# A change to a kernel

A Trainium2 kernel in Tile for eight cores. Each change is traced through the code before it is run; then its result is given, and at the end why.

## The inputs

From the reference program:

~~~python
D_MODEL = 1024
BATCH = 1
SEQ = 1024
DEPTH = 1
D_SSM = 1024
D_ATTN = 1024
D_MIX = D_SSM + D_ATTN
SSM_HEAD_DIM = 64
SSM_HEADS = D_SSM // SSM_HEAD_DIM
SSM_GROUPS = 2
SSM_HPG = SSM_HEADS // SSM_GROUPS
D_STATE = 128
D_CONV = 5
CHUNK = 128
CONV_CH = D_SSM + 2 * SSM_GROUPS * D_STATE
ATTN_HEAD_DIM = 64
ATTN_HEADS = D_ATTN // ATTN_HEAD_DIM
KV_HEADS = 4
Q_PER_KV = ATTN_HEADS // KV_HEADS
WINDOW = 128
BLK = 128
NUM_BUCKETS = 32
MAX_DISTANCE = 128
MAX_EXACT = 8
EPS = 1e-6
NEG_INF = -1e30
PROJ_SIZES = [
    D_SSM,
    CONV_CH,
    2 * SSM_HEADS,
    ATTN_HEADS * ATTN_HEAD_DIM,
    KV_HEADS * ATTN_HEAD_DIM,
    KV_HEADS * ATTN_HEAD_DIM,
    D_ATTN,
]
D_PROJ = int(sum(PROJ_SIZES))
PROJ_SPLITS = [int(s) for s in np.cumsum(PROJ_SIZES)[:-1]]
kernel_name = "hymba_ssd_swa_bidir_layer"
_drawn_inputs = setup_float32
def setup_float32(seed: int = 0) -> dict:
    key = jax.random.key(0)
    ks = jax.random.split(key, 16)
    f32 = jnp.float32
    x = jax.random.normal(ks[0], (BATCH, SEQ, D_MODEL), f32)
    norm_in_g = 1.0 + 0.02 * jax.random.normal(ks[1], (D_MODEL,), f32)
    w_in = jax.random.normal(ks[2], (D_MODEL, D_PROJ), f32) * D_MODEL ** -0.5
    conv_w = jax.random.normal(ks[3], (D_CONV, CONV_CH), f32) * D_CONV ** -0.5
    conv_b = 0.02 * jax.random.normal(ks[4], (CONV_CH,), f32)
    dt0 = jnp.exp(jax.random.uniform(ks[5], (2, SSM_HEADS), f32,
                                     math.log(1e-3), math.log(1e-1)))
    dt_bias = dt0 + jnp.log(-jnp.expm1(-dt0))
    a_log = jnp.log(jax.random.uniform(ks[6], (2, SSM_HEADS), f32, 1.0, 16.0))
    d_skip = 1.0 + 0.1 * jax.random.normal(ks[7], (SSM_HEADS,), f32)
    ssd_norm_g = 1.0 + 0.02 * jax.random.normal(ks[8], (D_SSM,), f32)
    rel_bias = 0.1 * jax.random.normal(ks[9], (NUM_BUCKETS, ATTN_HEADS), f32)
    sink = 0.5 * jax.random.normal(ks[10], (ATTN_HEADS,), f32)
    attn_norm_g = 1.0 + 0.02 * jax.random.normal(ks[11], (D_ATTN,), f32)
    w_out = jax.random.normal(ks[12], (DEPTH, D_MIX, D_MODEL), f32) * D_MIX ** -0.5
    final_norm_g = 1.0 + 0.02 * jax.random.normal(ks[13], (D_MODEL,), f32)
    return {"x": x, "norm_in_g": norm_in_g, "w_in": w_in, "conv_w": conv_w,
            "conv_b": conv_b, "dt_bias": dt_bias, "a_log": a_log, "d_skip": d_skip,
            "ssd_norm_g": ssd_norm_g, "rel_bias": rel_bias, "sink": sink,
            "attn_norm_g": attn_norm_g, "w_out": w_out, "final_norm_g": final_norm_g}
def setup_float32(seed=0):
    import zlib
    import numpy as np
    out = dict(_drawn_inputs(seed))
    spreads = {}
    factors = {'conv_b': 3.514,
     'ssd_norm_g': 6.181,
     'sink': 8.0,
     'attn_norm_g': 5.653,
     'final_norm_g': 2.738}
    for name, (base, spread) in spreads.items():
        noise = np.random.default_rng([zlib.crc32(name.encode()), seed]).standard_normal(out[name].shape)
        drawn = base * np.exp(spread * noise) if base else spread * noise
        out[name] = __import__('jax').numpy.asarray(drawn.astype(out[name].dtype))
    for name, factor in factors.items():
        out[name] = (out[name] * factor).astype(out[name].dtype)
    return out
def setup_inputs():
    return {k: jnp.asarray(v).astype(jnp.bfloat16) for k, v in setup_float32(0).items()}
~~~

## The kernel

This version passes the check below.

~~~python
import math
import numpy as np
import ml_dtypes
from concourse import mybir
import concourse.bass as bass
from concourse.replica_groups import get_cc_xor_peer_info
BF = mybir.dt.bfloat16
F32 = mybir.dt.float32
ACT = mybir.ActivationFunctionType
ALU = mybir.AluOpType
AX = mybir.AxisListType
ET = mybir.EngineType
GROUPS = [list(range(8))]
EPS = 1e-6
_dbg = None
def dump(name, ap):
    if _dbg is not None:
        _dbg(name, ap)
def input_shard_spec():
    return {"x": (None, ("core_a", "core_b", "hbm"), None)}
def _consts():
    t = np.arange(128)
    eye = np.eye(128)
    ule = (t[:, None] <= t[None, :]).astype(np.float32)
    uge = (t[:, None] >= t[None, :]).astype(np.float32)
    sgt = (t[:, None] > t[None, :]).astype(np.float32)
    slt = (t[:, None] < t[None, :]).astype(np.float32)
    ones = np.ones((128, 128), np.float32)
    j = np.arange(512)
    rel = j - 255
    half = 16
    n = np.abs(rel)
    nf = np.maximum(n, 1).astype(np.float32)
    large = 8 + (np.log(nf / np.float32(8)) / np.float32(math.log(16.0)) * np.float32(8)).astype(np.int32)
    large = np.minimum(large, half - 1)
    bucket = (rel > 0).astype(np.int32) * half + np.where(n < 8, n, large)
    oh = np.zeros((128, 512), np.float32)
    inw = n <= 128
    oh[bucket[inw], j[inw]] = 1.0
    oh[32, ~inw] = -1e30
    oh = np.concatenate([oh[:, 510::-1], oh[:, 511:]], axis=1)
    return np.concatenate([eye, ule, uge, sgt, slt, ones, oh], axis=1).astype(ml_dtypes.bfloat16)
def kernel(tc, ins, outs):
    nc = tc.nc
    out = outs[0]
    V, S, P, T = nc.vector, nc.scalar, nc.gpsimd, nc.tensor
    cst_d = nc.inline_tensor(_consts(), name="cst_tab")
    vd = nc.dram_tensor("vd_scratch", [16, 512], BF)
    x = ins["x"]
    w_in = ins["w_in"]
    w_out = ins["w_out"]
    def peer(logical, node, x):
        q = get_cc_xor_peer_info(logical, x, node_id_4=node)
        return dict(pid=q.peer_pid, routing_id=q.peer_routing_id, dma_engine_mask=q.peer_dma_mask)
    def ndma(logical, node, x):
        return bin(peer(logical, node, x)["dma_engine_mask"]).count("1")
    def ring_send(cc, recv, to_next, to_prev):
        for arm in tc.SwitchCoreId([ET.Pool], n=256):
            r = arm.logical % 8
            if r < 7:
                cc.remote_dma(to_next[0], to_next[1], remote_sem=recv, **peer(arm.logical, arm.node_id_4, r ^ (r + 1)))
            if r > 0:
                cc.remote_dma(to_prev[0], to_prev[1], remote_sem=recv, **peer(arm.logical, arm.node_id_4, r ^ (r - 1)))
    def ring_wait(cc, recv, acquire):
        for arm in tc.SwitchCoreId([ET.Pool], n=256):
            r = arm.logical % 8
            n = 0
            for o in (r - 1, r + 1):
                if 0 <= o < 8:
                    n += ndma(arm.logical ^ r ^ o, arm.node_id_4, r ^ o)
            cc.wait_inc(recv, n, acquire=acquire)
    with tc.sbuf_pool(name="sb", bufs=1) as sb, tc.psum_pool(name="ps", bufs=1) as ps, \
            tc.manual_schedule(engines={ET.PE, ET.DVE, ET.Activation, ET.Pool, ET.SP}):
        SHARE = {"gr0": "cwr", "gr1": "oht", "every": "dg", "Wo0": "Wbc", "Wo1": "Wxs0", "Wo2": "Wxs1", "Wo3": "Wq0", "Sf": "af", "Sb": "ab",
                 "snd2": "Wkv", "yd": "E", "oat": "xhn",
                 "mine": "xn1", "res": "Wz0", "fin": "Wz1", "car": "Wkv", "carb": "xhn2", "gfin": "xs", "gas": "xn1", "th0": "xpre", "th1": "Wq1"}
        def st(shape, dt, name):
            return sb.tile(shape, dt, name=name, tag=SHARE.get(name, name))
        def pa(name, shape=(128, 512), dt=F32):
            return ps.tile(list(shape), dt, name=name, tag="A", bufs=6)
        def pt(name, shape=(128, 1024), dt=BF):
            return ps.tile(list(shape), dt, name=name, tag="T", bufs=2)
        def evac(out_ap, in_ap, eng):
            if eng == "V":
                V.tensor_copy(out=out_ap, in_=in_ap)
            else:
                S.activation(out_ap, in_ap, ACT.Copy)
        def after(inst, dep, why):
            tc.add_manual_dep(inst.ins, dep.ins.name,
                              mybir.DependencyInfo(mybir.DependencyClass.Sync, mybir.DependencyReason.DATA), reason=why)
        chain = []
        def big(eng, **kw):
            d = eng.dma_start(**kw)
            if len(chain) >= 4:
                after(d, chain[-4], "load window")
            chain.append(d)
            return d
        def wload(name, c0, n):
            t = st([128, 8, n], BF, name)
            for hh in range(4):
                big(nc.sync, out=t[:, hh * 2:(hh + 1) * 2, :],
                    in_=w_in[hh * 256:(hh + 1) * 256, c0:c0 + n].rearrange("(k p) c -> p k c", p=128))
            return t
        cst = st([128, 768], BF, "cst")
        oht = st([33, 512], BF, "oht")
        rb = st([33, 16], BF, "rb")
        cwr = st([6, 1536], BF, "cwr")
        cbr = st([1, 1024], BF, "cbr")
        gin = st([8, 128], BF, "gin")
        gsm = st([16, 128], BF, "gsm")
        small = st([128, 96], BF, "small")
        cst32 = st([128, 4], F32, "cst32")
        P.memset(cst32[:, 0:1], EPS)
        P.memset(cst32[:, 1:2], 1.0)
        P.memset(cst32[:, 2:3], 4.0 * EPS)
        P.memset(cst32[:, 3:4], -0.5)
        NHALF = cst32[:, 3:4]
        P.memset(rb[:], 1.0)
        EPSC = cst32[:, 0:1]
        ONE32 = cst32[:, 1:2]
        xh = st([4, 1024], BF, "xh")
        V.memset(xh[:], 0.0)
        knb = st([128, 2, 512], BF, "knb")
        V.memset(knb[:], 0.0)
        X1 = st([128, 1024], BF, "x1")
        nc.sync.dma_start(out=X1[:], in_=x[0, :, :])
        nc.scalar.dma_start(out=gin[:], in_=ins["norm_in_g"][:].rearrange("(k p) -> k p", p=128))
        nc.sync.dma_start(out=cst[:], in_=cst_d[:, 0:768])
        nc.scalar.dma_start(out=cwr[0:5, :], in_=ins["conv_w"][:, :])
        nc.scalar.dma_start(out=cwr[5:6, :], in_=ins["conv_b"][:].unsqueeze(0))
        S.preload_act_table_set("natural_log_exp_and_others")
        I = cst[:, 0:128]
        ULE = cst[:, 128:256]
        UGE = cst[:, 256:384]
        SGT = cst[:, 384:512]
        SLT = cst[:, 512:640]
        ONES = cst[:, 640:768]
        Wbc = wload("Wbc", 2048, 544)
        nc.sync.dma_start(out=small[:, 32:64], in_=ins["a_log"][:, :].flatten().partition_broadcast(128))
        nc.sync.dma_start(out=small[:, 0:32], in_=ins["dt_bias"][:, :].flatten().partition_broadcast(128))
        Wkv = wload("Wkv", 3616, 512)
        nc.sync.dma_start(out=oht[:], in_=cst_d[0:33, 768:1280])
        nc.sync.dma_start(out=rb[0:32, :], in_=ins["rel_bias"][:, :])
        nc.sync.dma_start(out=cbr[:], in_=ins["conv_b"][0:1024].unsqueeze(0))
        Wxs = [wload("Wxs0", 1024, 512)]
        nc.sync.dma_start(out=small[:, 64:80], in_=ins["d_skip"][:].partition_broadcast(128))
        nc.sync.dma_start(out=small[:, 80:96], in_=ins["sink"][:].partition_broadcast(128))
        nc.sync.dma_start(out=gsm[0:8, :], in_=ins["ssd_norm_g"][:].rearrange("(k p) -> k p", p=128))
        nc.sync.dma_start(out=gsm[8:16, :], in_=ins["attn_norm_g"][:].rearrange("(k p) -> k p", p=128))
        Wxs.append(wload("Wxs1", 1536, 512))
        Wq = [wload("Wq0", 2592, 512)]
        biasT = st([128, 16, 384], BF, "biasT")
        kpad = st([128, 3, 4, 128], BF, "kpad")
        V.memset(kpad[:], 0.0)
        negA = st([128, 32], F32, "negA")
        def rstd_of(dst, ss, n):
            S.activation(dst, ss, ACT.Ln, scale=1.0 / n, bias=EPSC)
            S.activation(dst, dst, ACT.Exp, scale=-0.5)
        junk = st([128, 1024], BF, "junk")
        def normed(src, n, tag):
            ss = st([n, 1], F32, "ss" + tag)
            rs = st([n, 1], F32, "rs" + tag)
            S.activation(junk[0:n, :], src[:], ACT.Square, accum_out=ss[:])
            S.activation(rs[:], ss[:], ACT.Ln, scale=1.0 / 1024, bias=EPSC[0:n])
            S.activation(rs[:], rs[:], ACT.Exp, scale=-0.5)
            return rs
        ss1 = st([128, 2], F32, "ss1")
        rs1 = st([128, 1], F32, "rs1")
        S.activation(junk[:, 0:512], X1[:, 0:512], ACT.Square, accum_out=ss1[:, 0:1])
        V.tensor_tensor_reduce(out=junk[:, 512:1024], in0=X1[:, 512:1024], in1=X1[:, 512:1024], scale=1.0, scalar=0.0,
                               op0=ALU.mult, op1=ALU.add, accum_out=ss1[:, 1:2])
        V.tensor_scalar(out=ss1[:, 1:2], in0=ss1[:, 1:2], scalar1=1.0 / 1024, scalar2=EPS, op0=ALU.mult, op1=ALU.add)
        S.activation(rs1[:], ss1[:, 0:1], ACT.Ln, scale=1.0 / 1024, bias=ss1[:, 1:2])
        S.activation(rs1[:], rs1[:], ACT.Exp, scale=-0.5)
        xn1 = st([128, 1024], BF, "xn1")
        for i in range(2):
            V.tensor_scalar(out=xn1[:, i * 512:(i + 1) * 512], in0=X1[:, i * 512:(i + 1) * 512], scalar1=rs1[:], scalar2=None, op0=ALU.mult)
        warm = pa("warm")
        for i in range(2):
            T.matmul(warm[:], I, cst[:, 0:512], start=True, stop=True)
        gip = pa("gip", (128, 8))
        T.matmul(gip[:], gin[:], cst[0:8, 0:8], start=True, stop=True)
        gI = st([128, 8], F32, "gI")
        V.tensor_copy(out=gI[:], in_=gip[:])
        tp1 = pt("tpx1")
        for k in range(8):
            T.transpose(tp1[:, k * 128:(k + 1) * 128], xn1[:, k * 128:(k + 1) * 128], I)
        cps = pa("cps", (128, 72))
        for t in range(12):
            T.matmul(cps[:, t * 6:(t + 1) * 6], cwr[:, t * 128:(t + 1) * 128], cst[0:6, 0:6], start=True, stop=True)
        cw = st([128, 12, 6], F32, "cw")
        dg = st([128, 12, 5, 128], BF, "dg")
        def diag(t, eng):
            if eng == "P":
                P.tensor_tensor(out=dg[:, t, :, :], in0=I.unsqueeze(1).to_broadcast([128, 5, 128]),
                                in1=cw[:, t, 0:5].unsqueeze(2).to_broadcast([128, 5, 128]), op=ALU.mult)
                return
            for k in range(5):
                if eng == "V":
                    V.tensor_scalar(out=dg[:, t, k, :], in0=I, scalar1=cw[:, t, k:k + 1], scalar2=None, op0=ALU.mult)
                else:
                    S.activation(dg[:, t, k, :], I, ACT.Copy, scale=cw[:, t, k:k + 1])
        OWN = slice(2, 130)
        HAL = slice(0, 132)
        edge = st([128, 2], F32, "edge")
        for arm in tc.SwitchCoreId([ET.Pool], n=256):
            r = arm.logical % 8
            P.memset(edge[:, 0:1], 1e30 if r == 0 else 0.0)
            P.memset(edge[:, 1:2], 1e30 if r == 7 else 0.0)
        hT = st([128, 8, 132], BF, "hT")
        rcv = st([128, 8, 264], BF, "rcv")
        cm = tc.collective(replica_groups=GROUPS, shared_outs=[xh[:], knb[:], rcv[:]], sems=3)
        cc = cm.__enter__()
        xrecv, krecv, recv = cc.sems
        ring_send(cc, xrecv, (xh[0:2, :], X1[126:128, :]), (xh[2:4, :], X1[0:2, :]))
        ring_wait(cc, xrecv, [xh[:]])
        tpv = tp1[:].rearrange("p (k s) -> p k s", k=8)
        for k in (0, 4):
            V.tensor_tensor(out=hT[:, k:k + 4, 2:130], in0=tpv[:, k:k + 4, :], in1=gI[:, k:k + 4].unsqueeze(2).to_broadcast([128, 4, 128]), op=ALU.mult)
        V.tensor_copy(out=cw[:].rearrange("p a b -> p (a b)"), in_=cps[:])
        for t in (10, 11):
            diag(t, "P")
        xhn = st([4, 1024], BF, "xhn")
        rsh = normed(xh, 4, "h")
        V.tensor_scalar(out=xhn[:], in0=xh[:], scalar1=rsh[:], scalar2=None, op0=ALU.mult)
        S.activation(negA[:], small[:, 32:64], ACT.Exp)
        dps = pa("dps", (128, 32))
        for k in range(8):
            T.matmul(dps[:], hT[:, k, OWN], Wbc[:, k, 512:544], start=(k == 0), stop=(k == 7))
        tph = pt("tph", (128, 32))
        for k in range(8):
            T.transpose(tph[:, k * 4:(k + 1) * 4], xhn[:, k * 128:(k + 1) * 128], I[0:4, 0:4])
        tphv = tph[:].rearrange("p (k s) -> p k s", k=8)
        for c0, c1, d0 in ((0, 2, 0), (2, 4, 130)):
            V.tensor_tensor(out=hT[:, :, d0:d0 + 2], in0=tphv[:, :, c0:c1], in1=gI[:].unsqueeze(2).to_broadcast([128, 8, 2]), op=ALU.mult)
        u = st([128, 32], F32, "u")
        V.tensor_tensor(out=u[:], in0=dps[:], in1=small[:, 0:32], op=ALU.add)
        nu = st([128, 32], F32, "nu")
        V.scalar_tensor_tensor(out=nu[:], in0=u[:], scalar=-1.0, in1=u[:], op0=ALU.mult, op1=ALU.min)
        eu = st([128, 32], F32, "eu")
        S.activation(eu[:], nu[:], ACT.Exp)
        lu = st([128, 32], F32, "lu")
        S.activation(lu[:], eu[:], ACT.Ln, bias=ONE32)
        diag(8, "V")
        dt = st([128, 32], F32, "dt")
        V.scalar_tensor_tensor(out=dt[:], in0=u[:], scalar=0.0, in1=lu[:], op0=ALU.max, op1=ALU.add)
        a = st([128, 32], BF, "a")
        V.scalar_tensor_tensor(out=a[:], in0=dt[:], scalar=-1.0, in1=negA[:], op0=ALU.mult, op1=ALU.mult)
        xpre = st([128, 12, 132], BF, "xpre")
        def proj_pre(tiles, wt, c0, eng):
            pp = pa("pp_pre", (128, 3 * 132))
            n = len(tiles)
            for i, t in enumerate(tiles):
                for k in range(8):
                    T.matmul(pp[:, i * 132:(i + 1) * 132], wt[:, k, c0 + i * 128:c0 + (i + 1) * 128], hT[:, k, HAL],
                             start=(k == 0), stop=(k == 7))
            evac(xpre[:, tiles[0]:tiles[0] + n, :].rearrange("p a b -> p (a b)"), pp[:, 0:n * 132], eng)
        bc = st([128, 4, 128], BF, "bc")
        def conv_bc(i):
            pc = pa("pc", (128, 128))
            for k in range(5):
                T.matmul(pc[:], dg[:, 8 + i, k, :], xpre[:, 8 + i, k:k + 128], start=(k == 0), stop=(k == 4))
            S.activation(bc[:, i, :], pc[:], ACT.Silu, bias=cw[:, 8 + i, 5:6])
        xs = st([128, 1024], BF, "xs")
        def conv_xs(hf):
            pc = pa("pcx")
            T.matmul(pc[:], ONES[0:1, :], cbr[:, hf * 512:(hf + 1) * 512], start=True, stop=False)
            for t in range(4):
                for k in range(5):
                    T.matmul(pc[:, t * 128:(t + 1) * 128], xpre[:, hf * 4 + t, k:k + 128], dg[:, hf * 4 + t, k, :],
                             start=False, stop=(k == 4 and t == 3))
            S.activation(xs[:, hf * 512:(hf + 1) * 512], pc[:], ACT.Silu)
        proj_pre([8, 9], Wbc, 0, "V")
        diag(9, "V")
        proj_pre([10, 11], Wbc, 256, "V")
        cps2 = pa("cps2", (128, 96))
        T.matmul(cps2[:, 0:16], ULE, a[:, 0:16], start=True, stop=True)
        T.matmul(cps2[:, 16:32], UGE, a[:, 16:32], start=True, stop=True)
        T.matmul(cps2[:, 32:64], ONES, a[:], start=True, stop=True)
        T.matmul(cps2[:, 64:80], SGT, a[:, 0:16], start=True, stop=True)
        T.matmul(cps2[:, 80:96], SLT, a[:, 16:32], start=True, stop=True)
        kvs = st([128, 512], BF, "kvs")
        kp = pa("kp", (128, 256))
        for hf in range(2):
            for k in range(8):
                T.matmul(kp[:, hf * 128:(hf + 1) * 128], Wkv[:, k, hf * 128:(hf + 1) * 128], hT[:, k, OWN], start=(k == 0), stop=(k == 7))
        evac(kvs[:, 0:256], kp[:], "S")
        vp = pa("vp", (128, 256))
        for k in range(8):
            T.matmul(vp[:], hT[:, k, OWN], Wkv[:, k, 256:512], start=(k == 0), stop=(k == 7))
        evac(kvs[:, 256:512], vp[:], "S")
        diag(4, "V")
        for t in (0, 1, 2, 3):
            diag(t, "P")
        ring_send(cc, krecv, (knb[:, 0, :], kvs[:]), (knb[:, 1, :], kvs[:]))
        ecs = st([128, 96], F32, "ecs")
        S.activation(ecs[:], cps2[:], ACT.Exp)
        S.preload_act_table_set("silu_and_others")
        af = st([128, 16, 128], BF, "af")
        ab = st([128, 16, 128], BF, "ab")
        def bc128(o, c, m, q, eng):
            hs = slice(q * 8, (q + 1) * 8)
            eng.tensor_tensor(out=o[:, hs, :], in0=a[:, c + q * 8:c + (q + 1) * 8].unsqueeze(2).to_broadcast([128, 8, 128]),
                              in1=m.unsqueeze(1).to_broadcast([128, 8, 128]), op=ALU.mult)
        wd = st([128, 32], F32, "wd")
        bc128(ab, 16, UGE, 0, V)
        V.tensor_tensor(out=wd[:], in0=dt[:], in1=ecs[:, 64:96], op=ALU.mult)
        bc128(af, 0, ULE, 0, P)
        snd = st([128, 8, 264], BF, "snd")
        cdv = ecs[:, 32:64].rearrange("p (r d h) -> p d r h", r=2, d=8)
        shi = snd[:, :, 256:260].rearrange("p d (r h) -> p d r h", r=2)
        slo = snd[:, :, 260:264].rearrange("p d (r h) -> p d r h", r=2)
        P.tensor_copy(out=shi, in_=cdv)
        P.tensor_tensor(out=slo, in0=cdv, in1=shi, op=ALU.subtract)
        for t in (5, 6, 7):
            diag(t, "P")
        bc128(af, 0, ULE, 1, P)
        for i in range(4):
            conv_bc(i)
        vps = pa("vps", (16, 512))
        T.matmul(vps[:], rb[:], oht[:], start=True, stop=True)
        vsb = st([16, 512], BF, "vsb")
        V.tensor_scalar(out=vsb[:], in0=vps[:], scalar1=-1.0, scalar2=None, op0=ALU.mult)
        proj_pre([0, 1, 2], Wxs[0], 0, "V")
        proj_pre([3], Wxs[0], 384, "S")
        proj_pre([4, 5, 6], Wxs[1], 0, "V")
        proj_pre([7], Wxs[1], 384, "S")
        cbp = pa("cbp", (128, 256))
        for g in range(2):
            T.matmul(cbp[:, g * 128:(g + 1) * 128], bc[:, g, :], bc[:, 2 + g, :], start=True, stop=True)
        gps = pa("gps", (128, 16))
        T.matmul(gps[:], gsm[:], cst[0:16, 0:16], start=True, stop=True)
        gcol = st([128, 16], F32, "gcol")
        tpb = pt("tpb", (128, 256))
        for g in range(2):
            T.transpose(tpb[:, g * 128:(g + 1) * 128], bc[:, g, :], I)
        Bsn = st([128, 2, 128], BF, "Bsn")
        V.tensor_copy(out=Bsn[:].rearrange("p a b -> p (a b)"), in_=tpb[:])
        cbf = st([128, 2, 128], BF, "cbf")
        cbb = st([128, 2, 128], BF, "cbb")
        cbv = cbp[:].rearrange("p (g l) -> p g l", g=2)
        V.tensor_tensor(out=cbf[:], in0=cbv, in1=ULE.unsqueeze(1).to_broadcast([128, 2, 128]), op=ALU.mult)
        V.tensor_tensor(out=cbb[:], in0=cbv, in1=UGE.unsqueeze(1).to_broadcast([128, 2, 128]), op=ALU.mult)
        V.tensor_copy(out=gcol[:], in_=gps[:])
        conv_xs(0)
        conv_xs(1)
        nc.sync.dma_start(out=vd[:, :], in_=vsb[:])
        Wq.append(wload("Wq1", 3104, 512))
        for hh in range(4):
            big(nc.sync, out=biasT[:, hh * 4:(hh + 1) * 4, 0:384], in_=bass.AP(vd, hh * 4 * 512, [[1, 128], [512, 4], [1, 384]]))
        Wz = [wload(f"Wz{i}", 512 * i, 512) for i in range(2)]
        Wga = [wload(f"Wga{i}", 4128 + 512 * i, 512) for i in range(2)]
        xs3 = xs[:].rearrange("p (h d) -> p h d", h=16)
        Xf = st([128, 16, 64], BF, "Xf")
        Xb = st([128, 16, 64], BF, "Xb")
        xsD = st([128, 16, 64], BF, "xsD")
        Xfd = st([128, 16, 64], BF, "Xfd")
        Xbd = st([128, 16, 64], BF, "Xbd")
        def xmul(o, w, c, g, eng):
            hs = slice(g * 8, (g + 1) * 8)
            eng.tensor_tensor(out=o[:, hs, :], in0=xs3[:, hs, :],
                              in1=w[:, c + g * 8:c + (g + 1) * 8].unsqueeze(2).to_broadcast([128, 8, 64]), op=ALU.mult)
        def state(g):
            for di, Xd in ((0, Xfd), (1, Xbd)):
                sp = pa("sp")
                T.matmul(sp[:], Bsn[:, g, :], Xd[:, g * 8:(g + 1) * 8, :].rearrange("p a b -> p (a b)"), start=True, stop=True)
                evac(snd[:, g * 4:(g + 1) * 4, di * 128:(di + 1) * 128], sp[:].rearrange("p (d f) -> p d f", d=4), "VS"[di])
        xmul(Xfd, wd, 0, 0, V)
        xmul(Xbd, wd, 16, 0, V)
        state(0)
        zs = st([128, 1024], BF, "zs")
        gas = st([128, 1024], BF, "gas")
        xmul(Xfd, wd, 0, 1, V)
        xmul(Xbd, wd, 16, 1, V)
        bc128(ab, 16, UGE, 1, V)
        qT = st([128, 8, 128], BF, "qT")
        QP = {}
        def qproj(hf):
            QP[hf] = qp = pa("qp")
            for j in range(4):
                for k in range(8):
                    T.matmul(qp[:, j * 128:(j + 1) * 128], Wq[hf][:, k, j * 128:(j + 1) * 128], hT[:, k, OWN], start=(k == 0), stop=(k == 7))
        def q_evac(hf, engs):
            qv = QP[hf][:].rearrange("p (a m s) -> p a m s", a=2, m=2)
            for e in range(2):
                for aa in range(2):
                    o_ = qT[aa * 64:(aa + 1) * 64, hf * 4 + e * 2:hf * 4 + e * 2 + 2, :]
                    i_ = qv[e * 64:(e + 1) * 64, aa]
                    if engs[e * 2 + aa] == "S":
                        S.activation(o_, i_, ACT.Copy, scale=-0.125)
                    else:
                        V.tensor_scalar(out=o_, in0=i_, scalar1=-0.125, scalar2=None, op0=ALU.mult)
        qproj(0)
        ring_wait(cc, krecv, [knb[:]])
        for b, src in ((1, kvs[:, 0:256]), (0, knb[:, 0, 0:256]), (2, knb[:, 1, 0:256])):
            sv = src.rearrange("p (h s) -> p h s", h=2)
            P.tensor_copy(out=kpad[0:64, b, 0::2, :], in_=sv[0:64])
            P.tensor_copy(out=kpad[64:128, b, 1::2, :], in_=sv[64:128])
        xmul(Xf, dt, 0, 0, P)
        xmul(Xb, dt, 16, 0, P)
        xmul(xsD, small, 64, 0, P)
        state(1)
        q_evac(0, "SSSS")
        inc = cc.remote_dma_broadcast_einops(rcv[:], snd[:], remote_sem=recv, rearrange="R p S f -> S p R f")
        cc.wait_inc(recv, inc, acquire=[rcv[:]])
        cm.__exit__(None, None, None)
        rdec = st([128, 8, 4], F32, "rdec")
        P.tensor_tensor(out=rdec[:, :, 0:2], in0=rcv[:, :, 256:258], in1=rcv[:, :, 260:262], op=ALU.add)
        P.tensor_tensor(out=rdec[:, ::-1, 2:4], in0=rcv[:, :, 258:260], in1=rcv[:, :, 262:264], op=ALU.add)
        S.preload_act_table_set("exp_and_others")
        E = st([128, 16, 128], BF, "E")
        def e_block(q):
            gp = pa("gp")
            T.matmul(gp[:], SGT, af[:, q * 4:(q + 1) * 4, :].rearrange("p a b -> p (a b)"), start=True, stop=False)
            T.matmul(gp[:], SLT, ab[:, q * 4:(q + 1) * 4, :].rearrange("p a b -> p (a b)"), start=False, stop=True)
            S.activation(E[:, q * 4:(q + 1) * 4, :].rearrange("p a b -> p (a b)"), gp[:], ACT.Exp)
        Sf = st([128, 16, 128], BF, "Sf")
        Sb = st([128, 16, 128], BF, "Sb")
        def s_mul(g, eng):
            hs = slice(g * 8, (g + 1) * 8)
            eng.tensor_tensor(out=Sf[:, hs, :], in0=E[:, hs, :], in1=cbf[:, g, :].unsqueeze(1).to_broadcast([128, 8, 128]), op=ALU.mult)
            eng.tensor_tensor(out=Sb[:, hs, :], in0=E[:, hs, :], in1=cbb[:, g, :].unsqueeze(1).to_broadcast([128, 8, 128]), op=ALU.mult)
        snd2 = st([128, 8, 256], BF, "snd2")
        V.memset(snd2[:, 0, 0:128], 0.0)
        V.memset(snd2[:, 7, 128:256], 0.0)
        ctmp = st([128, 128], F32, "ctmp")
        def scan_f():
            for c in range(7):
                inc_ = rcv[:, c, 0:128]
                nxt = snd2[:, c + 1, 0:128]
                if c == 0:
                    P.tensor_copy(out=nxt, in_=inc_)
                    continue
                P.tensor_tensor(out=ctmp[:].rearrange("p (h d) -> p h d", h=2), in0=snd2[:, c, 0:128].rearrange("p (h d) -> p h d", h=2),
                                in1=rdec[:, c, 0:2].unsqueeze(2).to_broadcast([128, 2, 64]), op=ALU.mult)
                P.tensor_tensor(out=nxt, in0=ctmp[:], in1=inc_, op=ALU.add)
        def scan_b(lo, hi):
            for c in range(lo, hi):
                inc_ = rcv[:, 7 - c, 128:256]
                if c == 0:
                    V.tensor_copy(out=snd2[:, 6, 128:256], in_=inc_)
                    continue
                for h in range(2):
                    hs = slice(128 + h * 64, 192 + h * 64)
                    V.scalar_tensor_tensor(out=snd2[:, 6 - c, hs], in0=snd2[:, 7 - c, hs], scalar=rdec[:, c, 2 + h:3 + h],
                                           in1=rcv[:, 7 - c, hs], op0=ALU.mult, op1=ALU.add)
        vvb = [knb[:, 0, 256:512], kvs[:, 256:512], knb[:, 1, 256:512]]
        yps, yos = {}, {}
        ys = st([128, 1024], BF, "ys")
        sss = st([128, 2], F32, "sss")
        rs_ = st([128, 2], F32, "rs_")
        def y_diag(g):
            yps[g] = yp = pa("yp")
            T.matmul(yp[:], I, xsD[:, g * 8:(g + 1) * 8, :].rearrange("p a b -> p (a b)"), start=True, stop=False)
            for h in range(8):
                T.matmul(yp[:, h * 64:(h + 1) * 64], Sf[:, g * 8 + h, :], Xf[:, g * 8 + h, :], start=False, stop=False)
                T.matmul(yp[:, h * 64:(h + 1) * 64], Sb[:, g * 8 + h, :], Xb[:, g * 8 + h, :], start=False, stop=False)
        rcv2 = st([128, 8, 256], BF, "rcv2")
        r2v = rcv2[:].rearrange("p c (d f) -> p c d f", d=2)
        def a2a2():
            with tc.collective(replica_groups=GROUPS, shared_outs=[rcv2[:]], sems=1) as cc:
                (recv,) = cc.sems
                inc = cc.remote_dma_broadcast_einops(rcv2[:], snd2[:], remote_sem=recv, rearrange="R p S f -> S p R f")
                xmul(Xf, dt, 0, 1, P)
                xmul(Xb, dt, 16, 1, P)
                xmul(xsD, small, 64, 1, P)
                s_mul(1, P)
                cc.wait_inc(recv, inc, acquire=[rcv2[:]])
        scan_f()
        every32 = st([128, 4096], F32, "every")
        qproj(1)
        q_evac(1, "SSSS")
        Wo = []
        for i in range(4):
            t = st([128, 4, 1024], BF, f"Wo{i}")
            r0 = i * 512
            for hh in range(4):
                big(nc.sync, out=t[:, hh:hh + 1, :], in_=w_out[0, r0 + hh * 128:r0 + (hh + 1) * 128, :].rearrange("(k p) c -> p k c", p=128))
            Wo.append(t)
        gfin = st([128, 1024], BF, "gfin")
        nc.sync.dma_start(out=gfin[:], in_=ins["final_norm_g"][:].partition_broadcast(128))
        nsk = st([128, 16], F32, "nsk")
        V.tensor_scalar(out=nsk[:], in0=small[:, 80:96], scalar1=-1.0, scalar2=None, op0=ALU.mult)
        for hh in range(2):
            hs = slice(hh * 8, (hh + 1) * 8)
            V.tensor_scalar(out=biasT[:, hs, 0:128], in0=biasT[:, hs, 0:128], scalar1=edge[:, 1:2], scalar2=None, op0=ALU.add)
            V.tensor_scalar(out=biasT[:, hs, 256:384], in0=biasT[:, hs, 256:384], scalar1=edge[:, 0:1], scalar2=None, op0=ALU.add)
        nm = st([128, 16], F32, "nm")
        nskp = st([128, 16], F32, "nskp")
        V.tensor_copy(out=nskp[:].rearrange("p (f j a) -> p f j a", f=2, j=4), in_=nsk[:].rearrange("p (f a j) -> p f j a", f=2, a=2))
        den = st([128, 16], F32, "den")
        oat = st([128, 16, 64], BF, "oat")
        heads = [(hf, j, aa) for hf in range(2) for j in range(4) for aa in range(2)]
        SP, LG, PB, PT_, OP = {}, {}, {}, {}, {}
        def hid(i):
            hf, j, aa = heads[i]
            return hf * 8 + aa * 4 + j
        def a_scores(i):
            hf, j, aa = heads[i]
            h = hid(i)
            SP[i] = pa("sps", (128, 384))
            T.matmul(SP[i][:].rearrange("p (b s) -> p b s", b=3), qT[:, hf * 4 + (j % 2) * 2 + j // 2, :], kpad[:, :, hf * 2 + aa, :],
                     start=True, stop=True)
            LG[i] = sb.tile([128, 384], F32, name="lg", tag="lg", bufs=3)
            V.tensor_tensor_reduce(out=LG[i][:], in0=SP[i][:], in1=biasT[:, h, ::-1], scale=1.0, scalar=nsk[:, h:h + 1],
                                   op0=ALU.add, op1=ALU.min, accum_out=nm[:, i:i + 1])
        ES = {}
        def a_exp(i):
            h = hid(i)
            PB[i] = sb.tile([128, 384], BF, name="pb", tag="pb", bufs=4)
            S.activation(PB[i][:], LG[i][:], ACT.Exp, bias=nm[:, i:i + 1], scale=-1.0, accum_out=den[:, i:i + 1])
            if i % 4 == 3:
                es = ES[i // 4] = st([128, 4], F32, f"es{i // 4}")
                V.tensor_tensor(out=es[:], in0=nm[:, i - 3:i + 1], in1=nskp[:, i - 3:i + 1], op=ALU.subtract)
                S.activation(es[:], es[:], ACT.Exp)
        def cv4(ap, q):
            return ap[:, q // 2 * 512:(q // 2 + 1) * 512].rearrange("p (a j e d) -> p a j e d", a=2, j=2, e=2)[:, :, q % 2, :, :]
        GR = {}
        def es_fin(q):
            es = ES[q]
            V.tensor_tensor(out=es[:], in0=es[:], in1=den[:, q * 4:q * 4 + 4], op=ALU.add)
            V.reciprocal(out=es[:], in_=es[:])
        def a_gr(q, eng):
            GR[q] = st([128, 2, 2, 64], F32, f"gr{q}")
            for aa in range(2):
                eng.tensor_tensor(out=GR[q][:, aa, :, :], in0=cv4(gas[:], q)[:, aa], in1=ES[q][:, aa::2].unsqueeze(2).to_broadcast([128, 2, 64]), op=ALU.mult)
        def a_gate(q):
            V.tensor_tensor(out=ya[:, q * 256:(q + 1) * 256], in0=OP[q // 2][:, q % 2 * 256:(q % 2 + 1) * 256], in1=GR[q][:].rearrange("p a e d -> p (a e d)"), op=ALU.mult)
        def a_sq(q):
            S.activation(junk[:, q * 256:(q + 1) * 256], ya[:, q * 256:(q + 1) * 256], ACT.Square, accum_out=ssa[:, q:q + 1])
        def a_tr(i):
            tpp = pt("tpp", (128, 384))
            for b in range(3):
                T.transpose(tpp[:, b * 128:(b + 1) * 128], PB[i][:, b * 128:(b + 1) * 128], I)
            PT_[i] = sb.tile([128, 384], BF, name="pT", tag="pT", bufs=4)
            evac(PT_[i][:], tpp[:], "VS"[i % 2])
        def a_pv(i):
            hf, j, aa = heads[i]
            h = hid(i)
            if i % 8 == 0:
                OP[hf] = pa("op_")
            kv = hf * 2 + aa
            for b in range(3):
                c0 = j // 2 * 256 + aa * 128 + j % 2 * 64
                T.matmul(OP[hf][:, c0:c0 + 64], PT_[i][:, b * 128:(b + 1) * 128], vvb[b][:, kv * 64:(kv + 1) * 64],
                         start=(b == 0), stop=(b == 2))
        def y_off(g):
            for di in range(2):
                yos[g, di] = yo = pa("yo")
                T.matmul(yo[:].rearrange("p (c f) -> p c f", c=4), bc[:, 2 + g, :], r2v[:, g * 4:(g + 1) * 4, di, :], start=True, stop=True)
        YT = {}
        def y_scale(g):
            tmp = []
            for di in range(2):
                tt = st([128, 8, 64], BF, f"yt{g}{di}")
                V.tensor_tensor(out=tt[:], in0=yos[g, di][:].rearrange("p (h d) -> p h d", h=8),
                                in1=ecs[:, di * 16 + g * 8:di * 16 + g * 8 + 8].unsqueeze(2).to_broadcast([128, 8, 64]), op=ALU.mult)
                tmp.append(tt[:].rearrange("p a b -> p (a b)"))
            YT[g] = tmp
        def y_sum(g):
            y_diag(g)
            for di in range(2):
                T.matmul(yps[g][:], I, YT[g][di], start=False, stop=(di == 1))
        def y_mul(g):
            sl = slice(g * 512, (g + 1) * 512)
            V.tensor_tensor(out=ys[:, sl], in0=yps[g][:], in1=zs[:, sl], op=ALU.mult)
        ssa = st([128, 4], F32, "ssa")
        ya = oat[:].rearrange("p a b -> p (a b)")
        GP, TH = {}, {}
        def g_mm(i, ks):
            W = (Wz + Wga)[i]
            if ks == 0:
                GP[i] = pa("gap")
            for k in range(ks * 4, ks * 4 + 4):
                T.matmul(GP[i][:], hT[:, k, OWN], W[:, k, :], start=(k == 0), stop=(k == 7))
        def g_tanh(i):
            TH[i] = st([128, 512], F32, f"th{i % 2}")
            S.activation(TH[i][:], GP[i][:], ACT.Tanh, scale=0.5)
        def g_silu2(i):
            dst = (zs, gas)[i // 2]
            V.scalar_tensor_tensor(out=dst[:, i % 2 * 512:(i % 2 + 1) * 512], in0=TH[i][:], scalar=1.0, in1=GP[i][:], op0=ALU.add, op1=ALU.mult)
        def y_sq(g):
            S.activation(junk[:, g * 512:(g + 1) * 512], ys[:, g * 512:(g + 1) * 512], ACT.Square, accum_out=sss[:, g:g + 1])
        def y_rstd(g):
            S.activation(rs_[:, g:g + 1], sss[:, g:g + 1], ACT.Ln, scale=1.0 / 512, bias=cst32[:, 2:3])
            S.activation(rs_[:, g:g + 1], rs_[:, g:g + 1], ACT.Exp, scale=-0.5)
        yT = [st([128, 8, 128], BF, f"yT{i}") for i in range(2)]
        oacc, aacc = {}, []
        res = st([128, 1024], F32, "res")
        def korig(k):
            return k // 4 * 4 + k % 2 * 2 + k % 4 // 2
        def o_tr(which, y, ks, engs):
            tp = pt("tpy")
            for k in ks:
                T.transpose(tp[:, k * 128:(k + 1) * 128], y[:, k * 128:(k + 1) * 128], I)
            tv = tp[:].rearrange("p (k s) -> p k s", k=8)
            if engs == "X":
                g0, g1 = (which * 8 + korig(k) for k in ks)
                V.tensor_scalar(out=yT[which][:, ks[0], :], in0=tv[:, ks[0], :], scalar1=gcol[:, g0:g0 + 1], scalar2=None, op0=ALU.mult)
                S.activation(yT[which][:, ks[1], :], tv[:, ks[1], :], ACT.Copy, scale=gcol[:, g1:g1 + 1])
                return
            k = ks[0]
            gv = gcol[:, which * 8 + k:which * 8 + k + 4]
            if which:
                gv = gv.rearrange("p (a j) -> p j a", a=2)
                V.tensor_tensor(out=yT[1][:, k:k + 4, :].rearrange("p (j a) s -> p j a s", j=2), in0=tv[:, k:k + 4, :].rearrange("p (j a) s -> p j a s", j=2),
                                in1=gv.unsqueeze(3).to_broadcast([128, 2, 2, 128]), op=ALU.mult)
            else:
                V.tensor_tensor(out=yT[0][:, k:k + 4, :], in0=tv[:, k:k + 4, :], in1=gv.unsqueeze(2).to_broadcast([128, 4, 128]), op=ALU.mult)
        def o_mm(g, i):
            ob = oacc.setdefault((g, i), pa(f"oacc{g}{i}"))
            for k in range(g * 4, g * 4 + 4):
                T.matmul(ob[:], yT[0][:, k, :], Wo[g][:, k % 4, i * 512:(i + 1) * 512], start=(k % 4 == 0), stop=(k % 4 == 3))
        def o_res(g, i):
            sl = slice(i * 512, (i + 1) * 512)
            V.scalar_tensor_tensor(out=res[:, sl], in0=oacc[g, i][:], scalar=rs_[:, g:g + 1], in1=(X1, res)[g][:, sl], op0=ALU.mult, op1=ALU.add)
        def a_mm(i, ks):
            if not aacc:
                aacc.extend([pa("aacc0"), pa("aacc1")])
            for k in ks:
                T.matmul(aacc[i][:], yT[1][:, k, :], Wo[2 + k // 4][:, korig(k) % 4, i * 512:(i + 1) * 512], start=(k == 0), stop=(k == ks[-1] and k == 7))
        L1, L2, L3 = 1, 3, 5
        fill = {}
        def at(i, f, *a):
            fill.setdefault(i, []).append(lambda: f(*a))
        at(0, e_block, 0)
        at(0, e_block, 1)
        at(1, e_block, 2)
        at(1, e_block, 3)
        at(2, scan_b, 0, 4)
        at(3, scan_b, 4, 7)
        at(3, a2a2)
        at(4, s_mul, 0, V)
        at(7, es_fin, 0)
        at(10, es_fin, 1)
        at(14, es_fin, 2)
        at(17, es_fin, 3)
        for i, u in enumerate((2, 4, 6, 11)):
            at(u, g_mm, i, 0)
            at(u + 1, g_mm, i, 1)
            at(u + 2, g_tanh, i)
            at(u + 3, g_silu2, i)
        at(9, y_off, 0)
        at(10, y_scale, 0)
        at(11, y_off, 1)
        at(11, y_sum, 0)
        at(12, y_scale, 1)
        at(12, y_mul, 0)
        at(13, y_sum, 1)
        at(13, y_sq, 0)
        at(14, y_mul, 1)
        at(15, y_sq, 1)
        at(11, a_gr, 0, P)
        at(12, a_gr, 1, P)
        at(13, lambda: P.memset(every32[:], 0.0))
        at(15, a_gr, 2, P)
        at(14, a_gate, 0)
        at(14, a_gate, 1)
        at(15, a_sq, 0)
        at(15, a_sq, 1)
        at(14, o_tr, 0, ys, range(0, 4), (4,))
        at(15, o_mm, 0, 0)
        at(16, o_mm, 0, 1)
        at(16, y_rstd, 0)
        at(16, o_tr, 1, ya, range(0, 4), (4,))
        at(17, o_res, 0, 0)
        at(17, o_res, 0, 1)
        at(17, o_tr, 0, ys, range(4, 8), (4,))
        at(17, a_gr, 3, V)
        at(17, a_gate, 2)
        at(17, a_sq, 2)
        at(17, y_rstd, 1)
        at(18, o_mm, 1, 0)
        at(18, o_mm, 1, 1)
        at(19, o_tr, 1, ya, (4, 5), "X")
        at(19, a_mm, 0, range(4))
        at(19, o_res, 1, 0)
        at(19, o_res, 1, 1)
        for i in range(16 + L3):
            if i < 16:
                a_scores(i)
            if L1 <= i < 16 + L1:
                a_exp(i - L1)
            if L2 <= i < 16 + L2:
                a_tr(i - L2)
            if i >= L3:
                a_pv(i - L3)
            if i == 15:
                S.preload_act_table_set("natural_log_exp_and_others")
            for f in fill.get(i, ()):
                f()
        a_gate(3)
        o_tr(1, ya, (6, 7), "X")
        a_sq(3)
        a_mm(1, range(4))
        a_mm(0, (4, 5))
        a_mm(1, (4, 5))
        a_mm(0, (6, 7))
        a_mm(1, (6, 7))
        ra = st([128, 1], F32, "ra")
        V.tensor_reduce(out=ra[:], in_=ssa[:], axis=AX.X, op=ALU.add)
        S.activation(ra[:], ra[:], ACT.Ln, scale=1.0 / 1024, bias=cst32[:, 2:3])
        S.activation(ra[:], ra[:], ACT.Exp, scale=-0.5)
        fs = st([128, 2], F32, "fs")
        fr = st([128, 1], F32, "fr")
        fin = st([128, 1024], F32, "fin")
        mine = st([128, 1024], BF, "mine")
        HV = [slice(0, 512), slice(512, 1024)]
        for i in range(2):
            V.scalar_tensor_tensor(out=fin[:, HV[i]], in0=aacc[i][:], scalar=ra[:], in1=res[:, HV[i]], op0=ALU.mult, op1=ALU.add)
            S.activation(junk[:, HV[i]], fin[:, HV[i]], ACT.Square, accum_out=fs[:, i:i + 1])
        t32 = fin
        V.tensor_scalar(out=fr[:], in0=fs[:, 0:1], scalar1=1.0 / 1024, scalar2=EPS, op0=ALU.mult, op1=ALU.add)
        for i in range(2):
            V.tensor_tensor(out=t32[:, HV[i]], in0=fin[:, HV[i]], in1=gfin[:, HV[i]], op=ALU.mult)
        fr2 = st([128, 1], F32, "fr2")
        S.activation(fr2[:], fs[:, 1:2], ACT.Ln, scale=1.0 / 1024, bias=fr[:])
        S.activation(fr[:], fr2[:], ACT.Exp, scale=-0.5)
        V.tensor_scalar(out=mine[:, HV[0]], in0=t32[:, HV[0]], scalar1=fr[:], scalar2=None, op0=ALU.mult)
        S.activation(mine[:, HV[1]], t32[:, HV[1]], ACT.Copy, scale=fr[:])
        every = every32[:].bitcast(BF).rearrange("p (c r f) -> p c r f", c=4, r=8)
        outr = out[0].rearrange("(r p) (c f) -> p c r f", p=128, c=4)
        with tc.collective(replica_groups=GROUPS, shared_outs=[every], sems=4) as cc:
            sems = cc.sems
            for arm in tc.SwitchCoreId([ET.Pool], n=256):
                r = arm.logical % 8
                if r == 0:
                    cc.wait_entry_barrier(synchronizes=[every])
                    continue
                for c in range(4):
                    cc.remote_dma(every[:, c, r, :], mine[:, c * 256:(c + 1) * 256], remote_sem=sems[c], **peer(arm.logical, arm.node_id_4, r))
            nc.sync.dma_start(out=outr[:, :, 0, :], in_=mine[:].rearrange("p (c f) -> p c f", c=4))
            for c in range(4):
                for arm in tc.SwitchCoreId([ET.Pool], n=256):
                    if arm.logical % 8 == 0:
                        total = sum(ndma(arm.logical ^ k, arm.node_id_4, k) for k in range(1, 8))
                        cc.wait_inc(sems[c], total, acquire=[every[:, c]])
                nc.sync.dma_start(out=outr[:, c, 1:8, :], in_=every[:, c, 1:8, :])
~~~

## The check

Each version is built for the chip and then run in the instruction-level simulator with its race detector on. The run must end, and the outputs must be finite and agree with the reference within bounds. A version can fail by a data race, a semaphore race, a deadlock, NaN or inf, wrong values, a read of memory that it has not written, or a refusal by the build. The simulator fills memory that was never written with NaN and refuses most reads of bytes that still belong to an earlier tile. Tile gives a tile its slot at its first write; tiles of one tag take their slots in the order in which the code first writes them, while other ready work may be reordered; a deadlock over slots is found when the kernel is built. The race detector takes semaphore waits and drains, with what follows from them, as order. Queue order serves between TensorE's matmuls and transposes, except in the row-tile case below; on another engine it does not order a compute instruction's write after an earlier compute instruction's read, whatever the distance. It also counts as data races, when nothing orders them, two engines on one PSUM bank and 32-partition quadrant, reads included; two matmuls from different row tiles of one tiling mode into one bank and quadrant; and two Pool instructions in which different Q7 cores both read or both write the same 16 partitions, the cores being counted from each operand's start partition. A wait on an engine's compute instruction covers its earlier compute instructions. Most reads of SBUF or PSUM bytes last written under another tensor's name are refused, padding included.

## Change 1, to the kernel above

~~~diff
--- before.py
+++ after.py
@@ -525,7 +525,7 @@
             for aa in range(2):
                 eng.tensor_tensor(out=GR[q][:, aa, :, :], in0=cv4(gas[:], q)[:, aa], in1=ES[q][:, aa::2].unsqueeze(2).to_broadcast([128, 2, 64]), op=ALU.mult)
         def a_gate(q):
-            V.tensor_tensor(out=ya[:, q * 256:(q + 1) * 256], in0=OP[q // 2][:, q % 2 * 256:(q % 2 + 1) * 256], in1=GR[q][:].rearrange("p a e d -> p (a e d)"), op=ALU.mult)
+            V.tensor_tensor(out=ya[:, q * 256:(q + 1) * 256], in0=OP[q][:], in1=GR[q][:].rearrange("p a e d -> p (a e d)"), op=ALU.mult)
         def a_sq(q):
             S.activation(junk[:, q * 256:(q + 1) * 256], ya[:, q * 256:(q + 1) * 256], ACT.Square, accum_out=ssa[:, q:q + 1])
         def a_tr(i):
@@ -537,12 +537,12 @@
         def a_pv(i):
             hf, j, aa = heads[i]
             h = hid(i)
-            if i % 8 == 0:
-                OP[hf] = pa("op_")
+            if i % 4 == 0:
+                OP[i // 4] = pa("op_", (128, 256))
             kv = hf * 2 + aa
             for b in range(3):
-                c0 = j // 2 * 256 + aa * 128 + j % 2 * 64
-                T.matmul(OP[hf][:, c0:c0 + 64], PT_[i][:, b * 128:(b + 1) * 128], vvb[b][:, kv * 64:(kv + 1) * 64],
+                c0 = aa * 128 + j % 2 * 64
+                T.matmul(OP[i // 4][:, c0:c0 + 64], PT_[i][:, b * 128:(b + 1) * 128], vvb[b][:, kv * 64:(kv + 1) * 64],
                          start=(b == 0), stop=(b == 2))
         def y_off(g):
             for di in range(2):
@@ -650,32 +650,32 @@
         at(13, y_sq, 0)
         at(14, y_mul, 1)
         at(15, y_sq, 1)
-        at(11, a_gr, 0, P)
-        at(12, a_gr, 1, P)
+        at(10, a_gr, 0, P)
+        at(10, a_gr, 1, P)
+        at(12, a_gate, 0)
+        at(13, a_gate, 1)
         at(13, lambda: P.memset(every32[:], 0.0))
         at(15, a_gr, 2, P)
-        at(14, a_gate, 0)
-        at(14, a_gate, 1)
         at(15, a_sq, 0)
         at(15, a_sq, 1)
         at(14, o_tr, 0, ys, range(0, 4), (4,))
+        at(15, o_tr, 1, ya, range(0, 4), (4,))
+        at(16, y_rstd, 0)
         at(15, o_mm, 0, 0)
         at(16, o_mm, 0, 1)
-        at(16, y_rstd, 0)
-        at(16, o_tr, 1, ya, range(0, 4), (4,))
-        at(17, o_res, 0, 0)
-        at(17, o_res, 0, 1)
-        at(17, o_tr, 0, ys, range(4, 8), (4,))
+        at(16, o_tr, 0, ys, range(4, 8), (4,))
         at(17, a_gr, 3, V)
         at(17, a_gate, 2)
         at(17, a_sq, 2)
+        at(17, o_res, 0, 0)
+        at(17, o_res, 0, 1)
         at(17, y_rstd, 1)
-        at(18, o_mm, 1, 0)
+        at(17, o_mm, 1, 0)
         at(18, o_mm, 1, 1)
-        at(19, o_tr, 1, ya, (4, 5), "X")
+        at(18, o_tr, 1, ya, (4, 5), "X")
+        at(18, o_res, 1, 0)
+        at(19, o_res, 1, 1)
         at(19, a_mm, 0, range(4))
-        at(19, o_res, 1, 0)
-        at(19, o_res, 1, 1)
         for i in range(16 + L3):
             if i < 16:
                 a_scores(i)
~~~

### Trace

1. Hunks in diff order.
 - `a_gate`: the PSUM operand becomes `OP[q][:]`, a whole [128,256] fp32 tile, in place of half of a [128,512] tile.
 - `a_pv`: a new `pa("op_", (128, 256))` every 4 heads, key `i // 4`; `c0 = aa*128 + (j%2)*64`. Tag "A", bufs=6: four tiles where there were two.
 - Fill table: `a_gr` 0 and 1 move to trip 10; `a_gate` 0 to 12 and 1 to 13. `o_tr(1, ya, 0..3)` moves 16→15, `o_tr(0, ys, 4..7)` 17→16, `o_mm(1,0)` 18→17, `o_tr(1, ya, (4,5))` 19→18 and `o_res(1,0)` 19→18. Some registrations change place within a trip. Buffers touched include `GR`, `ya`, `yT`, `res`, `oacc` (tag "A"), `tpy` (tag "T", bufs=2). No semaphore is touched.

2. Shapes and indices of the new `op_`. `heads` runs hf, then j, then aa, so i=0..3 gives (j,aa) = (0,0),(0,1),(1,0),(1,1). That makes c0 = 0, 128, 64, 192. The four 64-column pieces fill 256 columns once. For i=4..7, j=2,3 gives the same four offsets in `OP[1]`; formerly they were 256 + the same. Last trip i=15: j=3, aa=1, c0=192, in `OP[3]`. `a_gate(q)` reads 256 columns against `GR[q]` of 2*2*64 = 256. The values match the former layout.

3. Accumulation bits. Each head's three matmuls run start, middle, stop before the next head starts, so a later start clears bits only of finished groups. `OP[1]` sits in another bank from `OP[0]`, since PSUM tiles pad to a bank. Nothing accumulates across heads.

4. Producers for the moved `a_gr`. `g_silu2(2)` comes at 6+3 = 9 and writes `gas[:, 0:512]`. `es_fin(0)` is at 7. `es_fin(1)` is at 10, registered ahead of `a_gr`; it needs den[4..7], where `a_exp(7)` runs at trip 8. `cv4` with q=0,1 reads only `gas` columns 0..511. All are written under their own names first. `a_gr(2)` at 15 follows `g_silu2(3)` at 14.

5. Producers for the moved `a_gate`. `OP[0]` is finished by `a_pv(3)` at trip 8 and `OP[1]` by `a_pv(7)` at trip 12; the gates are at 12 and 13. `OP[2]` is finished by `a_pv(11)` at 16, gate at 17. `OP[3]` is finished by `a_pv(15)` at 20, gate after the loop. `ya` is `oat` on the slot of `xhn`, whose last read is the `tph` transposes, long before. Data order holds.

6. Slots of tag "A": are six enough, with more `op_` tiles alive? Lifetimes from first write to last access, by trip:
 - `sps` i: `a_scores(i)` only, written by TensorE and read by the VectorE reduce right after it.
 - OP[0]: 5 → 12 (`a_gate(0)`); OP[1]: 9 → 13; OP[2]: 13 → 17; OP[3]: 17 → after the loop.
 - GP[0]: 2→5; GP[1]: 4→7; GP[2]: 6→9; GP[3]: 11→14 (`at(u + 3, g_silu2, i)` with u=11).
 - yo of g=0, two tiles: 9→10; yo of g=1, two tiles: 11→12.
 - yps[0]: 11→12; yps[1]: 13→14.

7. First trips. Trip 5: `sps` beside GP[0] and GP[1], then OP[0] opens: few alive. Trip 9 start: OP[0] and GP[2] alive, then `sps`=3; OP[1] opens at `a_pv(4)`, then two yo tiles. After `g_silu2(2)` frees GP[2] the count is 4. Trip 10 start: OP[0], OP[1], yo, yo, `sps` = 5. `y_scale(0)` then frees two.

8. Trip 11. Start: OP[0], OP[1], `sps` 11 = 3, and `sps` goes with its reduce, leaving 2. Fill order at 11: `g_mm(3,0)` opens GP[3], 3 alive. `y_off(1)` opens two, 5 alive. `y_sum(0)` calls `y_diag(0)`, whose `pa("yp")` makes 6. No fill entry at 11 releases any of these six.

9. Trip 12. The body begins with `a_scores(12)`, whose matmul is the first write of `SP[12]`, a seventh tile. Which of the six has had its last access by then?
 - OP[0]: `a_gate(0)`, fill of 12, VectorE.
 - OP[1]: still receives `a_pv(7)` in trip 12 and is read by `a_gate(1)` in 13.
 - GP[3]: `g_mm(3,1)` in the fill of 12, `g_silu2(3)` at 14.
 - yo(1,0), yo(1,1): `y_scale(1)`, fill of 12, VectorE.
 - yps[0]: `y_mul(0)`, fill of 12, VectorE.
 None is released.

10. Can one of these VectorE readers run earlier? `tc.manual_schedule(engines={ET.PE, ET.DVE, ...})` names every engine, so each queue is taken in code order. On VectorE at 12 the `tensor_tensor_reduce` of `a_scores(12)` comes ahead of `y_scale(1)`, `y_mul(0)`, `a_gate(0)`, in that order. The reduce waits for the `SP[12]` matmul; that matmul waits for a slot; every slot that could come free waits for a VectorE instruction behind the reduce. The cycle closes.

11. Cross-check with the former code: there OP of hf=0 alone was alive (5→14) at trip 11, since hf=1 opens at `a_pv(8)`, trip 13. Alive were OP, GP[3], yo, yo, yps[0] = 5, and `sps` 12 made exactly 6. The constant `bufs=6` agrees with that count; the new `OP[1]` at trip 9 adds the one that does not fit.

12. Remaining places. Trip 17: OP[2], oacc00 and oacc01, OP[3], `sps` no longer opened after 15, then oacc10: at most 5. Trip 19: OP[3], oacc11, aacc0. Tag "T": each `tpp` and `tpy` is evacuated right after its transposes in code order, so two suffice. `o_mm(1,0)` at 17 reads `yT[0]` 4..7, written by the `o_tr` of trip 16, whose `ys` half came from `y_mul(1)` at 14. `o_res(1,0)` at 18 follows `o_res(0,0)` and `y_rstd(1)` at 17. `o_tr(1, ya, (4,5))` at 18 follows `a_gate(2)` at 17. These close.

13. Weighing: values, shapes and data order hold. The slot count at trip 12 needs seven tiles of tag "A" with six slots, and all the releases stand behind the blocked reduce on VectorE. That holds on every schedule that keeps code order per engine, and it would be found while the kernel is built. The remaining doubt is whether the scheduler could pull `y_scale(1)` ahead. The forecast is a deadlock over PSUM slots.

Verdict before the run: it deadlocks (chance of passing: 7 in 100).

### Result

The version deadlocked.

~~~text
concourse.bass_interp.DeadlockException: Deadlock detected!
Tile sps_2940 (needed by I-2941, InstMatmult from kernel.py::502) is waiting for a slot of tag 'A' of pool 'ps' (bufs=6); all of that tag's slots are held by gap_2911, op__2775, op__2860, yo_2916, yo_2918, yp_2920.
If the tiles on a line above must be live at the same time, raise bufs= for their tag or give some of them another tag.
Core 0, ins I-2943, InstCustomDveAnt from kernel.py::505 deadlocked waiting for instruction I-2941, InstMatmult from kernel.py::502 to complete in instruction I-2943
Core 0, ins I-2947, InstTensorTensor from kernel.py::514 deadlocked waiting for instruction I-2943, InstCustomDveAnt from kernel.py::505 to start in instruction I-2947
Core 0, ins I-2948, InstActivation from kernel.py::515 deadlocked waiting for instruction I-2947, InstTensorTensor from kernel.py::514 to complete in instruction I-2948
Core 0, ins I-2950, InstMatmult from kernel.py::534 deadlocked waiting for instruction I-2941, InstMatmult from kernel.py::502 to start in instruction I-2950
Core 0, ins I-2951, InstMatmult from kernel.py::534 deadlocked waiting for instruction I-2950, InstMatmult from kernel.py::534 to start in instruction I-2951
Core 0, ins I-2952, InstMatmult from kernel.py::534 deadlocked waiting for instruction I-2951, InstMatmult from kernel.py::534 to start in instruction I-2952
Core 0, ins I-2954, InstActivation from kernel.py::87 deadlocked waiting for instruction I-2950, InstMatmult from kernel.py::534 to complete in instruction I-2954
Core 0, ins I-2954, InstActivation from kernel.py::87 deadlocked waiting for instruction I-2952, InstMatmult from kernel.py::534 to complete in instruction I-2954
Core 0, ins I-2954, InstActivation from kernel.py::87 deadlocked waiting for instruction 
~~~

## Trying a fix

Step 9 found this fault: sps_2940 is the tile of `a_scores(12)`, and its six holders are gap_2911, op__2775, op__2860, yo_2916, yo_2918 and yp_2920. PSUM has no spare bank, so yp_2920 must open after the reduce I-2943, keeping the split `op_` tiles.

~~~diff
--- before.py
+++ after.py
@@ -644,5 +644,5 @@
         at(10, y_scale, 0)
         at(11, y_off, 1)
-        at(11, y_sum, 0)
+        at(12, y_sum, 0)
         at(12, y_scale, 1)
         at(12, y_mul, 0)
~~~

Trip 12 now starts with two `op_`, one `gap` and two `yo` tiles, so `SP[12]` is the sixth. Its reduce releases it before `y_sum(0)` opens `yp`. In trip 12 `y_sum(0)` still precedes `y_scale(1)`, `y_mul(0)` and `a_gate(0)`. `YT[0]` dates from trip 10, and `y_sum(1)` at 13 finds free slots. The remaining risk is a second fault, hidden so far, among the moved gates and transposes; the recount shows none. Chance of passing: 91 in 100.

The patched version passed the check.

The run confirms that opening `yp` in trip 12 breaks the cycle and that no fault in the moved gates and transposes was hidden; the patched version was not run on a chip. The patch cures the fault, keeps the whole change, and gives up queueing `y_sum(0)` ahead of `a_scores(12)`. "must open after the reduce" is too strong: by count, `y_scale(1)` in trip 11 would free two slots, untried.

## Why change 1 failed

A tile of a full tag gets its slot at its first write, and that write waits for the last access of a holder. If each such access is queued behind an instruction that needs the new tile, no order exists. The message and the check's text give the rule. Before the change one `op_` tile served heads 0 to 7, which left the sixth slot for `SP[12]`.

On a chip. The build stops while the instructions are being ordered, so no program exists and nothing reaches a chip.

The trace in hindsight. Steps 8 to 10 decided it, and they hold; step 11's count of the former code, five plus `sps`, recounts to exactly six. The doubt left in step 13, whether `y_scale(1)` could be pulled ahead, is settled: the build kept the order and stopped. Steps 2 to 5 and 12, on values, data order and later trips, were not reached by the first run; the patched version ran through those places and passed.

To carry over. When a change adds live tiles to a tag under a manual schedule, as splitting a PSUM accumulator does, count the live tiles at each first write. Where no slot is free, check whether every holder's last access is queued behind an instruction that needs the new tile.
